# A change to a kernel

A Trainium2 kernel in raw Bass. Each change is traced through the code before it is run; then its result is given, and at the end why.

## The inputs

From the reference program:

~~~python
D_MODEL = 1024
BATCH = 1
SEQ = 512
DEPTH = 1
CHUNK = 64
QBLK = 128
N_MIXERS = 4
N_MEM = 256
ATT_HEADS = 16
ATT_HD = D_MODEL // ATT_HEADS
ML_HEADS = 4
ML_DK = D_MODEL // 2 // ML_HEADS
ML_DV = D_MODEL // ML_HEADS
GLA_HEADS = 4
GLA_DK = D_MODEL // 2 // GLA_HEADS
GLA_DV = D_MODEL // GLA_HEADS
GLA_RANK = 16
GLA_TAU = 16.0
XA_HEADS = 4
XA_HD = D_MODEL // XA_HEADS
D_FF = 2816
CONV_W = 3
DN_ALPHA = (2.0 * DEPTH) ** 0.25
DN_BETA = (8.0 * DEPTH) ** -0.25
LN_EPS = 1e-5
RMS_EPS = 1e-6
FOX_F_BIAS = 2.0
ML_F_BIAS = 3.0
SB_IN = 3 * D_MODEL
FOX_IN = 3 * D_MODEL + ATT_HEADS
ML_WIDTHS = [ML_HEADS * ML_DK, ML_HEADS * ML_DK, ML_HEADS * ML_DV, ML_HEADS * ML_DV, ML_HEADS, ML_HEADS]
GLA_WIDTHS = [GLA_HEADS * GLA_DK, GLA_HEADS * GLA_DK, GLA_HEADS * GLA_DV, GLA_HEADS * GLA_DV, GLA_RANK]
F32 = jnp.float32
HEAD_A = 64
N_HEADS_A = 8
C_A = N_HEADS_A * HEAD_A
R_DECAY = 64
R_ICLR = 64
R_VRES = 32
GN_EPS = HEAD_A * 1e-5
C_B = 512
C_C = 512
N_POOL_GROUPS = 4
def setup_inputs(seed=0):
    out = dict(first_inputs(seed))
    for name, value in second_inputs(seed + 1).items():
        if name != "x":
            out[name + "_2"] = value
    return out
def setup_inputs(seed=0):
    import zlib
    import numpy as np
    out = dict(_drawn_inputs(seed))
    spreads = {}
    factors = {'ffn_conv_b': 4.148,
     'rwkv_w_up_2': 28.766,
     'rwkv_a0_2': 4.333,
     'rwkv_k_k_2': 13.595,
     'rwkv_gn_b_2': 7.606,
     'rwkv_k_a_2': 2.693}
    for name, (base, spread) in spreads.items():
        noise = np.random.default_rng([zlib.crc32(name.encode()), seed]).standard_normal(out[name].shape)
        drawn = base * np.exp(spread * noise) if base else spread * noise
        out[name] = __import__('jax').numpy.asarray(drawn.astype(out[name].dtype))
    for name, factor in factors.items():
        out[name] = (out[name] * factor).astype(out[name].dtype)
    return out
~~~

## The kernel

This version passes the check below. Parts that the changes do not touch are left out, as marked.

~~~python
import numpy as np
from contextlib import ExitStack
import concourse.bass as bass
from concourse import mybir
F32 = mybir.dt.float32
F32R = mybir.dt.float32r
ALU = mybir.AluOpType
ACT = mybir.ActivationFunctionType
P = 128
SEQ = 512
MEM = 256
D = 1024
KB = D // P
HD_A = 64
PAIRS = D // P
XA_HEADS = 4
D_FF = 2816
FFB = D_FF // P
# ... lines 19 to 23 left out
RMS_EPS = 1e-6
# ... lines 25 to 32 left out
U0, _u = {}, 0
for _name, _n in STAGE_UNITS:
    U0[_name] = _u
    _u += _n
UNITS = _u
UNITS_OF = dict(STAGE_UNITS)
# ... lines 39 to 41 left out
EXTRA = tuple(U0["up"] + n for n in range(4)) + (U0["rwkv"] + 4, U0["rwkv"] + 5)
# ... lines 43 to 53 left out
PAIR_UNIT = [18, 21, 24, 27, 30, 33, 36, 38]
# ... lines 55 to 64 left out
VEC_WIDTHS = [("ln_g", 24), ("ln_b", 24), ("ffn_conv", 3 * 2 * FFB), ("ffn_conv_b", 2 * FFB), ("pre", 8), ("post", 8),
# ... lines 66 to 75 left out
CONST_WIDTHS = [("ident", P), ("mean", P), ("heads", P), ("strict", P),
# ... lines 77 to 83 left out
REGION = {0: (0, 512), 3: (512, 128), 1: (640, 384), 2: (1024, 256)}
SCORES = 1280
QUERIES = {3: (0, 512), 2: (512, 384), 0: (896, 128), 1: (1024, 256)}
FIRST_TURNED = {(PAIRS - 2, 1): (0, 1, 2, 3), (PAIRS - 1, 0): (3, 1, 0, 2), (PAIRS - 1, 1): (0, 1, 2, 3)}
def first_part(g, h):
# ... lines 89 to 95 stand in the diff
    with ctx:
        def sem(name):
            return ctx.enter_context(nc.semaphore(name))
        def at(name, shape, kb, dt=F32):
            assert -2 * RING <= kb and BASE + int(kb * 1024) + 4 * int(np.prod(shape[1:])) <= nc.sbuf_usable_end, name
# ... lines 101 to 105 left out
        H = at("H", [P, KB, SEQ], 32)
        x_hi = at("x_hi", [P, KB, SEQ], 48, F32R)
        x_lo = at("x_lo", [P, KB, SEQ], 64, F32R)
        Y = at("Y", [P, KB, SEQ], 80)
# ... lines 110 to 114 left out
        acc2 = at("acc2", [P, SEQ], 107.5)
        sqv = at("sqv", [P, 2, SEQ], 109.5)
        rstd = at("rstd", [P, SEQ], 113.5)
        zero = at("zero", [P, SEQ], 113.5)
        A0 = 115.5
        scratch = dict(tmp=tmp, acc=acc, acc2=acc2, sqv=sqv, rstd=rstd)
        wo_scratch = dict(tmp=at("wo_tmp", [P, 2, SEQ], A0 + 61), acc=at("wo_acc", [P, SEQ], A0 + 65),
                          acc2=at("wo_acc2", [P, SEQ], A0 + 67), sqv=at("wo_sqv", [P, 2, SEQ], A0 + 69),
                          rstd=at("wo_rstd", [P, SEQ], A0 + 73))
        def norm_tile(n, name):
            return wo_scratch[name] if n == "wo" else scratch[name]
# ... lines 126 to 153 left out
        conv = at("conv", [P, 4, SEQ], 88)
# ... lines 155 to 159 left out
        gmean = at("gmean", [P, 3], A0 + 96.25)
# ... lines 161 to 219 left out
        t_hi = [at(f"t_hi{n}", [P, QB, HS], hi, F32R) for n, (hi, lo) in enumerate(T_AT)]
        t_lo = [at(f"t_lo{n}", [P, QB, HS], lo, F32R) for n, (hi, lo) in enumerate(T_AT)]
        t_val = [at(f"t_val{n}", [P, QB, HS], lo) for n, (hi, lo) in enumerate(T_AT)]
        S_AT = (A0 + 88, 24, 28, A0 + 92)
        s_hi = [at(f"s_hi{n}", [P, UNIT // 2], kb, F32R) for n, kb in enumerate(S_AT)]
        s_lo = [at(f"s_lo{n}", [P, UNIT // 2], kb + 2, F32R) for n, kb in enumerate(S_AT)]
        s_val = [at(f"s_val{n}", [P, UNIT // 2], kb + 2) for n, kb in enumerate(S_AT)]
        gates = at("gates", [P, 4, SEQ], A0 + 80)
        bt = at("bt", [P, 4, SEQ], 105.5)
        outs = at("outs", [P, 2, KB, SEQ // 2], 48)
        ps = ctx.enter_context(nc.psum_tensor("ps", [P, 8, 512], F32))
        quarter = ps[:].rearrange("p b (q n) -> p (b q) n", n=HS)
        def s_place(n, p):
            return (0, 1 + p % 2, 3)[n]
        def LORA_BANK(part, j):
            return 4 + 2 * (j % 2) + part
# ... lines 236 to 242 stand in the diff
            return ps[:, 2 + 3 * h:5 + 3 * h, :].rearrange("p b n -> p (b n)")
        def C(name, n=P):
            return con[:, C0[name]:C0[name] + n]
        def V(name, j=0):
            return vcol[:, bass.ds(V0[name] + j, 1)]
        ident = C("ident")
# ... lines 249 to 266 left out
            return ps[:, JOINT_BANK[half][n], HALF[n % 2]]
        def acc_done(k, j):
            return BEFORE["acc_made"]["down"] + 1 + 5 * (k + 1) + j + 1
        HALF = [slice(0, SEQ // 2), slice(SEQ // 2, SEQ)]
        def xo_cols(n):
# ... lines 272 to 278 stand in the diff
        params_in = sem("params_in")
        x_in = [sem(f"x_in{a}") for a in range(len(X_PIECES))]
        con_in = sem("con_in")
        mem_in = [sem(f"mem_in{a}") for a in range(2)]
        whi_made = sem("whi_made")
        wlo_made = sem("wlo_made")
        unit_done = sem("unit_done")
        evac = sem("evac")
        x_split = sem("x_split")
        x_cast = sem("x_cast")
        zero_made = sem("zero_made")
        m_split = sem("m_split")
        mv_taken = sem("mv_taken")
        out_sent = sem("out_sent")
# ... lines 293 to 310 stand in the diff
        BEFORE = {s: {n: sum(list(c.values())[:k]) for k, n in enumerate(c)} for s, c in EACH.items()}
        NORMS = {"wo": 0, "xo": 1, "down": 2}
        var_made0 = sem("var_made0")
        msq_made = sem("msq_made")
        centred = sem("centred")
        ln_made = sem("ln_made")
        rstd_made = sem("rstd_made")
        y_made = sem("y_made")
        acc_made = sem("acc_made")
        sq_made = sem("sq_made")
        acc2_made = sem("acc2_made")
        sums_done = sem("sums_done")
        var_made = sem("var_made")
# ... lines 324 to 426 left out
        half_tile_s = sem("half_tile")
# ... lines 428 to 436 left out
        fin_s = sem("fin")
        fin0_s = sem("fin0")
        fin_p = sem("fin_p")
# ... lines 440 to 442 left out
        def _(sp):
            half = UNIT // 2
            sp.dma_start(stage[:, 0, 0:half], w[0, :, 0:half]).then_inc(first_in, 16)
            for a, (k0, k1) in enumerate(X_PIECES):
                if a == 1:
                    sp.dma_start(stage[:, 0, half:UNIT], w[0, :, half:UNIT]).then_inc(landed[0], 16)
                if a > 1:
                    sp.dma_start(stage[:, a - 1, :], w[a - 1]).then_inc(landed[a - 1], 16)
                sp.dma_start(H[:, k0:k1, :], xT[:, k0:k1, :]).then_inc(x_in[a], 16)
            sp.dma_start(con[:], const[:, 0:C0["levels"]]).then_inc(con_in, 16)
            for a in range(2):
                sp.dma_start(mem[:, 4 * a:4 * a + 4, :], memT[:, 4 * a:4 * a + 4, :]).then_inc(mem_in[a], 16)
            sp.dma_start(vcol[:], vec).then_inc(params_in, 16)
            with sp.Fori(1, U0["xo"] // RING + 1) as i:
                for j in range(RING):
                    sp.wait_ge(unit_done, RING * i + (j - RING + CREDIT + 1))
                    sp.dma_start(stage[:, j, :], w[RING * i + j]).then_inc(landed[j], 16)
            for j in range(RING):
                u, extra = U0["xo"] + RING + j, U0["up"] + j
                sp.wait_ge(unit_done, u - RING + CREDIT + 1)
                sp.dma_start(stage[:, u % RING, :], w[u]).then_inc(landed[u % RING], 16)
                sp.wait_ge(xa_pv, 2 * XA_HEADS)
                sp.dma_start(unit_stage(extra), w[extra]).then_inc(extra_in[EXTRA.index(extra) % EXTRA_PLACES], 16)
            for u in range(U0["up"] + RING, U0["up"] + 2 * RING):
                sp.wait_ge(unit_done, u - 2 * RING + CREDIT + 1)
                sp.dma_start(stage[:, u % RING, :], w[u]).then_inc(landed[u % RING], 16)
            with sp.Fori(U0["up"] // RING + 2, U0["rwkv"] // RING) as i:
                for j in range(RING):
                    sp.wait_ge(unit_done, RING * i + (j - RING + CREDIT + 1))
                    sp.dma_start(stage[:, j, :], w[RING * i + j]).then_inc(landed[j], 16)
            for u in range(U0["rwkv"], U0["rwkv"] + 2 * RING):
                if u in EXTRA:
                    sp.wait_ge(unit_done, U0["rwkv"] + CREDIT)
                    sp.dma_start(unit_stage(u), w[u]).then_inc(extra_in[EXTRA.index(u) % EXTRA_PLACES], 16)
                else:
                    sp.wait_ge(unit_done, u - RING + CREDIT + 1)
                    sp.dma_start(stage[:, u % RING, :], w[u]).then_inc(landed[u % RING], 16)
            with sp.Fori(U0["rwkv"] // RING + 2, UNITS // RING) as i:
                for j in range(RING):
                    sp.wait_ge(unit_done, RING * i + (j - RING + CREDIT + 1))
                    sp.dma_start(stage[:, j, :], w[RING * i + j]).then_inc(landed[j], 16)
            for u in range(UNITS // RING * RING, UNITS):
                sp.wait_ge(unit_done, u - RING + CREDIT + 1)
# ... lines 486 to 507 stand in the diff
            def product(out, u, slot, hi, lo, ready=None, blocks=8, k0=0, last_k=None, done=True, between=None):
                pe.wait_ge(wlo_made, 2 * u + 1)
                for k in range(blocks):
                    if k == 4:
                        pe.wait_ge(wlo_made, 2 * u + 2)
# ... lines 513 to 527 left out
            def two_products(u, hi, lo, hi_ready, lo_ready, order=None, ahead=None, banks=None):
# ... lines 529 to 540 left out
                for at_n, (n, k) in enumerate(order):
# ... lines 542 to 544 left out
                    if first_n[n] == at_n:
                        pe.wait_ge(wlo_made, 2 * (u + n) + 2)
# ... lines 547 to 563 left out
            def first_values(j):
                u = V_UNITS[0][j]
                for k in (2 * j, 2 * j + 1):
# ... lines 567 to 576 left out
                    pe.wait_ge(wlo_made, 2 * u + k % 2 + 1)
# ... lines 578 to 580 left out
            def wide_product(u, j, hi, lo, tokens, bank):
                for k in (2 * j, 2 * j + 1):
                    cols = slice((k % 2) * SEQ, (k % 2 + 1) * SEQ)
                    wh, wl = w_hi[:, u % RING, cols], w_lo[:, u % RING, cols]
                    pe.wait_ge(wlo_made, 2 * u + k % 2 + 1)
# ... lines 586 to 632 left out
            def both_scores(g):
                pe.wait_ge(evac, K_TAKEN[g] + CREDIT)
                for part, (k, q) in enumerate(((k_hi, q_hi), (k_hi, q_lo), (k_lo, q_hi))):
# ... lines 636 to 645 left out
            def turn_shares(g, h):
                pe.wait_ge(sb_w, NS * (2 * g + h) + NS)
                for j in FIRST_TURNED[g, h] if (g, h) in FIRST_TURNED else range(NS):
                    for i in range(j, NS):
                        to, of = REGION[j][0] + (i - j) * P, QUERIES[i][0] + j * P
                        mm = pe.transpose(scores(h)[:, to:to + P], share[h][:, of:of + P], ident)
# ... lines 652 to 670 left out
            last = PAIRS - 1
            for g in range(last):
                pair(g)
            both_scores(last)
            def wo_sums():
                for n, (made, key, src) in enumerate(((acc_made, "acc_made", "acc"), (acc2_made, "acc2_made", "acc2"))):
                    pe.wait_ge(made, KB + BEFORE[key]["wo"])
                    pe.matmul(ps[:, 2 + n, :], C("mean"), norm_tile("wo", src)[:], start=True, stop=True).then_inc(sums_done, 1)
            def tiles(n, hi, lo, hi_ready, lo_ready, order=None, ahead=None, evacuated=True):
                if evacuated:
# ... lines 681 to 721 stand in the diff
                if n == "out":
                    if t > 2:
                        pe.wait_ge(evac, t - 2 + (EV0[n] + CREDIT))
                elif n == "wo":
                    if t in WO_READ:
                        pe.wait_ge(y_made, WO_READ[t] + BEFORE["y_made"]["wo"] + CREDIT)
                elif t != 2:
                    pe.wait_ge(y_made, t + (BEFORE["y_made"][n] + CREDIT - 1))
                bank = OUT_BANK(t) if n == "out" else WO_BANKS[t] if n == "wo" else 6 if t == 2 else u % 2
# ... lines 731 to 735 left out
            pe.wait_ge(sb_o, last)
            tiles("wo", o_rows, o_rows_lo, lambda k: (sb_o, k + 1), lambda k: (sb_o, k + 1),
                  [(n, k) for n in range(3) for k in range(7)] + [(n, 7) for n in range(3)],
                  {12: lambda: turn_shares(last, 0), 14: lambda: pe.wait_ge(sb_first_soft, 2),
                   17: lambda: turn_shares(last, 1), 18: lambda: pv(last, 2)}, evacuated=False)
            pe.wait_ge(y_made, 5 + BEFORE["y_made"]["wo"] + CREDIT)
            mem_product(U0["mem"], 4, between={4: wo_sums})
            mem_product(U0["mem"] + 1, 5)
            def xa_scores(h):
                if h >= 1:
                    pe.wait_ge(xa_exp, NS * h)
                pe.wait_ge(evac, EV0["xq"] + CREDIT + 2 * h + 2)
                pe.wait_ge(xa_split, XA_KEYS[h])
                for n, (q, k) in enumerate(((xq_hi, mk_hi), (xq_hi, mk_lo), (xq_lo, mk_hi))):
# ... lines 750 to 757 left out
            def xa_turn(h):
# ... lines 759 to 761 left out
                for m in range(MEM // P):
                    for t in range(NS):
                        mm = pe.transpose(ps[:, 4 + m, t * P:(t + 1) * P], prob[:, h % 2, t, m * P:(m + 1) * P], ident)
                    mm.then_inc(xa_turned, 1)
            def xa_values(h):
# ... lines 767 to 770 left out
                for d in range(2):
                    cols = slice((2 * h + d) * P, (2 * h + d + 1) * P)
                    for n, (v, p) in enumerate(((mv_lo, pT_hi), (mv_hi, pT_hi), (mv_hi, pT_lo))):
# ... lines 774 to 779 left out
            for h in range(XA_HEADS):
# ... lines 781 to 783 left out
                for d in range(2 if h else 0):
                    u = U0["xq"] + 2 * h + d
                    pe.wait_ge(evac, EV0["xq"] + 2 * h + d + CREDIT - 1)
# ... lines 787 to 792 left out
            def xo_sums(half, parts=range(2)):
                for n in parts:
                    made, src, bank = ((acc_made, acc, XO_MEAN[half]), (acc2_made, acc2, XO_VAR[half]))[n]
                    pe.wait_ge(made, BEFORE["acc_made" if n == 0 else "acc2_made"]["xo"] + 8 + 2 * half)
                    pe.matmul(ps[:, bank, HALF[half]], C("mean"), src[:, HALF[half]], start=True, stop=True).then_inc(sums_done, 1)
            def xo_half(t, half, between):
                u, o = U0["xo"] + t, ps[:, XO_BANK[half][t], HALF[half]]
                for k in range(KB):
                    if not half and k % 4 == 0:
                        pe.wait_ge(wlo_made, 2 * u + 1 + k // 4)
# ... lines 803 to 808 left out
                mm.then_inc(unit_done if half else half_tile_s, 1)
            pe.wait_ge(evac, EV0["xo"] + CREDIT)
# ... lines 811 to 814 left out
                tile("xo", t, o_rows, o_rows_lo)
# ... lines 816 to 820 left out
            def halves(u0, banks, key, half, order, ahead):
                first_n = {n: order.index((n, k)) for n, k in reversed(order)}
                first_k = {k: order.index((n, k)) for n, k in reversed(order)}
                def low(at_n):
                    n, k = order[at_n]
                    if first_k[k] == at_n:
                        pe.wait_ge(x_ready, KB * half + k + 1 + BEFORE["x_ready"][key])
# ... lines 828 to 831 left out
                for at_n, (n, k) in enumerate(order):
# ... lines 833 to 835 left out
                    if first_n[n] == at_n and not half:
                        pe.wait_ge(wlo_made, 2 * u + 1)
                    if k == 4 and not half:
                        pe.wait_ge(wlo_made, 2 * u + 2)
                    if first_k[k] == at_n:
                        pe.wait_ge(xhi_made, KB * half + k + 1 + BEFORE["xhi_made"][key])
# ... lines 842 to 851 left out
            pe.wait_ge(evac, EV0["up"] + CREDIT)
# ... lines 853 to 876 left out
            down_tile(0, U0["down"], 0, first=True)
            pe.wait_ge(ff_conv, UP_BANKS + 2 * FFB)
            pe.wait_ge(evac, EV0["down"] + CREDIT)
            down_tile(1, U0["down"] + DOWN_UNITS, 1)
            for t in range(2, KB - 1):
                pe.wait_ge(y_made, t + (BEFORE["y_made"]["down"] + CREDIT - 1))
                down_tile(t, U0["down"] + DOWN_UNITS * t, t % 2)
            def joint_sums():
                for n, (at_n, src) in enumerate(((MU, acc), (VAR, acc2), (GB, acc5), (GY, acc4), (ROOT2, acc3))):
                    pe.wait_ge(acc_made, acc_done(KB - 1, (0, 2, 1, 3, 4)[n]))
                    pe.matmul(joint_place(0, at_n), C("mean"), src[:, HALF[0]], start=True, stop=True).then_inc(sums_done, 1)
# ... lines 888 to 891 left out
            def joint_late(src, table):
                for at_n, m in table:
                    pe.matmul(joint_place(1, at_n), m, src, start=False, stop=True, skip_group_check=True).then_inc(sums_done, 1)
# ... lines 895 to 897 left out
            def joint_square_sums():
                pe.wait_ge(sq_made, BEFORE["sq_made"]["down"] + KB + 1)
                joint_late(sqv[:, (KB - 1) % 2, HALF[1]], ((VAR, C("mean")), (ROOT2, mean_g[:, 0, :])))
            def down_half(half):
                for c in range(DOWN_UNITS):
                    u = U0["down"] + DOWN_UNITS * (KB - 1) + c
                    for k in range(min(8, FFB - 8 * c)):
                        if not half and k % 4 == 0:
                            pe.wait_ge(wlo_made, 2 * u + 1 + k // 4)
# ... lines 907 to 916 left out
                if not half:
                    mm.then_inc(half_tile_s, 1)
            pe.wait_ge(acc_made, BEFORE["acc_made"]["down"] + 1)
            pe.matmul(ps[:, 2, 0:3 * KB], C("mean"), gcol[:, 0:3, :].rearrange("p a n -> p (a n)"), start=True, stop=True).then_inc(sums_done, 1)
# ... lines 921 to 932 left out
            pe.wait_ge(evac, EV0["rwkv"] + CREDIT)
# ... lines 934 to 1321 left out
        def _(act):
# ... lines 1323 to 1376 left out
            def pair(g):
                u, last = PAIR_UNIT[g], g == PAIRS - 1
# ... lines 1379 to 1409 left out
                act.activation(norm_tile(n, "sqv")[:, p, :], Y[:, k, :], ACT.Square).then_inc(sq_made, 1)
# ... lines 1411 to 1421 left out
                act.activation(norm_tile(n, "rstd")[:], norm_tile(n, "rstd")[:], ACT.Ln).then_inc(ln_made, 1)
                act.wait_ge(ln_made, 1 + BEFORE["ln_made"][n])
                act.activation(ps[:, 3, :], norm_tile(n, "rstd")[:], ACT.Exp, scale=-0.5).then_inc(rstd_made, 1)
# ... lines 1425 to 1433 left out
            tiles("wo")
# ... lines 1435 to 1439 left out
            def xa_soft(h):
# ... lines 1441 to 1443 left out
                for t in range(NS):
                    act.activation(prob[:, h % 2, t, :], ps[:, 2 + t // 2, (t % 2) * MEM:(t % 2 + 1) * MEM], ACT.Exp,
                                   bias=soft_max[:, h, t:t + 1], scale=float(D // XA_HEADS) ** -0.5,
# ... lines 1447 to 1511 left out
            def ff_taken(t, i=0):
# ... lines 1513 to 1515 left out
                act.activation(conv[:, t % UP_BANKS, :], ps[:, t % UP_BANKS, :], ACT.Identity,
                               scale=V("ffn_conv", (4 + t % 2) * FFB + p),
                               bias=V("ffn_conv_b", (t % 2) * FFB + p)).then_inc(evac, 1)
# ... lines 1519 to 1566 left out
            def h_made_of(half, k):
                act.wait_ge(normed, KB * half + k + 1 + BEFORE["normed"]["down"])
                act.activation(H[:, k, HALF[half]], Y[:, k, HALF[half]], ACT.Identity,
                               bias=V("ln_b", KB * NORMS["down"] + k)).then_inc(h_made, 1)
# ... lines 1571 to 1635 left out
            for j in range(CA):
                act.wait_ge(rw_sig_s, SIG_MADE(1, j))
                act.activation(rw_f[:, j, :], rw_a[:, j, :], ACT.Identity, bias=oka[:, j:j + 1],
                               scale=V("k_a", j)).then_inc(rw_f_s, 1)
# ... lines 1640 to 1651 left out
            act.activation(rw_ld[:], rw_ld[:], ACT.Exp, scale=DECAY).then_inc(rw_e_s, 1)
            act.activation(gfac[:], gfac[:], ACT.Exp, scale=DECAY).then_inc(rw_e_s, 1)
# ... lines 1654 to 1657 left out
            act.activation(rw_n[64:128, 1::2, :], ps[0:64, 5:8:2, :], ACT.Ln, bias=tiny[0:64]).then_inc(rw_sqrt_s, 1)
            act.wait_ge(rw_sqrt_s, 1)
            act.activation(rw_n[:], rw_n[:], ACT.Exp, scale=-0.5).then_inc(rw_sqrt_s, 1)
# ... lines 1661 to 1765 left out
            def conv_taken(j):
                t, c = j // 4, j % 4
                act.wait_ge(unit_done, U0["conv"] + j + CREDIT + 1)
# ... lines 1769 to 1786 left out
            for j in range(CA):
                act.activation(rw_L[:, j, :], rw_L[:, j, :], ACT.Identity, bias=V("gn_b", j)).then_inc(gn_act_s, 1)
            act.wait_ge(gn_mm_s, 1)
            act.activation(g_mu[:], ps[:, 4:8, :], ACT.Copy, scale=1.0 / HD_A).then_inc(gn_act_s, 1)
# ... lines 1791 to 1795 left out
            act.activation(g_rs[:], g_rs[:], ACT.Ln).then_inc(gn_act_s, 1)
            act.wait_ge(gn_act_s, CA + 4)
            act.activation(g_rs[:], g_rs[:], ACT.Exp, scale=-0.5).then_inc(gn_act_s, 1)
# ... lines 1799 to 1855 left out
            def first_step():
                b = U0["branch"]
# ... lines 1858 to 1871 left out
            def step(m, p):
                b, g = U0["branch"] + 3 * p, 2 * (m % 2)
# ... lines 1874 to 1901 left out
            def merged_hi(k):
                act.wait_ge(br_sum_s, k + (2 * KB + 2))
                act.activation(mg_hi[:, k, :], Y[:, k, :], ACT.Copy).then_inc(mg_hi_made_s, 1)
# ... lines 1905 to 1907 left out
                    if k >= 0:
                        merged_hi(k)
            for k in range(KB - 2, KB):
                merged_hi(k)
# ... lines 1912 to 1918 stand in the diff
                act.activation(sqv[:, j % 2, :], ps[:, OUT_BANK(j), :], ACT.Square).then_inc(sq_made, 1)
# ... lines 1920 to 1945 stand in the diff
                for part in parts:
                    cols = slice(part * UNIT // 2, (part + 1) * UNIT // 2)
                    pool.wait_ge(whi_made, 2 * step * i + (2 * b + part + 1))
                    pool.tensor_tensor(unit_lo(b)[:, cols], unit_stage(b)[:, cols], unit_hi(b)[:, cols].bitcast(F32),
                                       ALU.subtract).then_inc(wlo_made, 1)
# ... lines 1951 to 1957 left out
            def split_x(n):
                with pool.Fori(0, KB) as k:
                    pool.wait_ge(h_made, k + 1 + BEFORE["h_made"][n])
                    pool.wait_ge(xhi_made, k + 1 + BEFORE["xhi_made"][n])
                    pool.tensor_tensor(x_lo[:, k, :], H[:, k, :], x_hi[:, k, :].bitcast(F32),
                                       ALU.subtract).then_inc(x_ready, 1)
            splits(U0["wo"] + AHEAD, KB + 1)
            split_x("wo")
# ... lines 1966 to 1969 left out
            def up_x_lo(half, k):
                pool.wait_ge(h_made, KB * half + k + 1 + BEFORE["h_made"]["xo"])
                pool.wait_ge(xhi_made, KB * half + k + 1 + BEFORE["xhi_made"]["xo"])
                pool.tensor_tensor(x_lo[:, k, HALF[half]], H[:, k, HALF[half]], x_hi[:, k, HALF[half]].bitcast(F32),
# ... lines 1974 to 1979 left out
            def ff_low(p, slot):
                pool.wait_ge(ff_hi, p + 1)
                pool.tensor_tensor(f_lo[:, p, :], conv[:, slot, :], f_hi[:, p, :].bitcast(F32),
# ... lines 1983 to 2081 left out
            for j in range(16):
                split_lo(U0["conv"] + AHEAD + j)
# ... lines 2084 to 2099 left out
            def pair_lo(p, n):
                u, part, after = ((0, 0, 3), (1, 1, 1), (0, 1, 4), (1, 0, 2))[n]
                b = U0["branch"] + 3 * p
# ... lines 2103 to 2105 left out
                pool.tensor_tensor(w_lo[:, slot, cols], stage[:, slot, cols], w_hi[:, slot, cols].bitcast(F32),
                                   ALU.subtract).then_inc(wlo_made, 1)
# ... lines 2108 to 2110 left out
            for p in range(2 * QB):
                if p == 0:
                    pool_lo(CA - 1)
                else:
                    split_lo(U0["branch"] + 3 * p + 2)
                pair_los(p + 1)
            def merged_lo(k):
                pool.wait_ge(mg_hi_made_s, k + 1)
                pool.tensor_tensor(mg_lo[:, k, :], Y[:, k, :], mg_hi[:, k, :].bitcast(F32),
                                   ALU.subtract).then_inc(mg_ready_s, 1)
            for m in range(4):
                split_lo(U0["branch"] + 24 + 3 * m + 2)
# ... lines 2123 to 2128 left out
                    if k >= 0:
                        merged_lo(k)
            for k in range(KB - 2, KB):
                merged_lo(k)
            split_lo(U0["out"] + 2)
# ... lines 2134 to 2140 stand in the diff
        def _(dve):
            chain = [0]
            def link(ins):
                chain[0] += 1
                ins.then_inc(link_s, 1)
                dve.wait_ge(link_s, chain[0])
            dve.memset(zero[:], 0.0).then_inc(zero_made, 1)
            for a, (k0, k1) in enumerate(X_PIECES):
                at_a = slice(k0, k1)
                dve.wait_ge(x_cast, k1)
                dve.tensor_tensor(x_lo[:, at_a, :], H[:, at_a, :], x_hi[:, at_a, :].bitcast(F32), ALU.subtract).then_inc(x_split, 1)
# ... lines 2152 to 2174 left out
            link(dve.tensor_copy(self_one[:, SEQ - P:SEQ], ident))
# ... lines 2176 to 2227 left out
            def add(n, k, p):
# ... lines 2229 to 2236 left out
                total, sq = ps[:, WO_ACC2, :], norm_tile(n, "sqv")[:, p, :]
                dve.wait_ge(sq_made, k + (1 + BEFORE["sq_made"][n]))
                if k:
                    dve.wait_ge(acc2_made, k + BEFORE["acc2_made"][n])
                    ins = dve.tensor_tensor(total if k < KB - 1 else norm_tile(n, "acc2")[:], total, sq, ALU.add)
                else:
                    ins = dve.tensor_copy(total, sq)
                ins.then_inc(acc2_made, 1)
            def add_square(n, k, p):
                dve.wait_ge(sq_made, k + (1 + BEFORE["sq_made"][n]))
                dve.wait_ge(acc2_made, k + (1 + BEFORE["acc2_made"][n]))
                dve.tensor_tensor(norm_tile(n, "acc2")[:], norm_tile(n, "acc2")[:], norm_tile(n, "sqv")[:, p, :], ALU.add).then_inc(acc2_made, 1)
            def centre(n, k):
                dve.tensor_tensor(Y[:, k, :], Y[:, k, :], ps[:, 2, :], ALU.subtract).then_inc(centred, 1)
            def scale(n, k):
# ... lines 2252 to 2254 left out
            def norm(n):
                dve.wait_ge(msq_made, 1 + BEFORE["msq_made"][n])
                dve.wait_ge(sums_done, 2 + BEFORE["sums_done"][n])
# ... lines 2258 to 2260 left out
                dve.tensor_scalar(norm_tile(n, "rstd")[:], ps[:, 3, :], LN_EPS, None, ALU.max).then_inc(var_made, 1)
                for k in range(3):
                    centre(n, k)
                dve.wait_ge(rstd_made, 1 + BEFORE["rstd_made"][n])
# ... lines 2265 to 2268 left out
            tiles("wo")
# ... lines 2270 to 2295 left out
            def xa_parts(h):
                two = slice(2 * h, 2 * h + 2)
                if h == 0:
                    dve.wait_ge(evac, EV0["xq"] + CREDIT)
                link(dve.tensor_copy(mk_hi[:, two, :], mem_k[:, two, :]))
                dve.tensor_tensor(mk_lo[:, two, :], mem_k[:, two, :], mk_hi[:, two, :].bitcast(F32), ALU.subtract).then_inc(xa_split, 1)
                for d in range(2):
                    dve.wait_ge(evac, EV0["xq"] + CREDIT + 2 * h + d + 1)
# ... lines 2304 to 2314 left out
            def xo_y(n):
# ... lines 2316 to 2320 left out
                else:
                    if half:
                        dve.wait_ge(unit_done, U0["xo"] + k + 1 + CREDIT)
                    else:
                        dve.wait_ge(half_tile_s, k - 5)
# ... lines 2326 to 2338 left out
            def xo_add_square(n):
                cols = xo_cols(n)
                total, sq = ps[:, XO_ACC2, cols], sqv[:, n % 2, cols]
                dve.wait_ge(sq_made, n + (1 + BEFORE["sq_made"]["xo"]))
                if n:
                    dve.wait_ge(acc2_made, n + BEFORE["acc2_made"]["xo"])
# ... lines 2345 to 2347 left out
                ins.then_inc(acc2_made, 1)
            def xo_variance(half):
                cols, v = HALF[half], ps[:, XO_VAR[half], HALF[half]]
                dve.wait_ge(msq_made, half + 1 + BEFORE["msq_made"]["xo"])
                dve.wait_ge(sums_done, 2 * half + 2 + BEFORE["sums_done"]["xo"])
# ... lines 2353 to 2355 left out
                dve.tensor_scalar(rstd[:, cols], v, LN_EPS, None, ALU.max).then_inc(var_made, 1)
# ... lines 2357 to 2359 left out
            def xo_scale(half, k):
                y = Y[:, k, HALF[half]]
                dve.wait_ge(rstd_made, half + 1 + BEFORE["rstd_made"]["xo"])
# ... lines 2363 to 2398 left out
            with dve.Fori(0, FFB // 2) as i:
                for j in range(UP_BANKS):
                    p = 2 * i + j // 2
                    tap = lambda c: V("ffn_conv", (2 * c + j % 2) * FFB + p)
                    dve.wait_ge(evac, UP_BANKS * i + (EV0["up"] + j + CREDIT + 1))
# ... lines 2404 to 2429 left out
            def joint_add(k, cols, n):
                y, sq = Y[:, k, cols], sqv[:, k % 2, cols]
# ... lines 2432 to 2515 left out
            dve.wait_ge(rstd_made, 3 + BEFORE["rstd_made"]["down"])
# ... lines 2517 to 2524 left out
            def shift(t):
                dst = rw_rk[:, t - 1, :] if 1 <= t <= 8 else rw_vz[:, t - 9, :] if t else lora[:]
                dve.wait_ge(evac, t + (EV0["rwkv"] + CREDIT + 1))
# ... lines 2528 to 2626 left out
            def conv_out(t):
                B, Cc, Uu = (cb[:, t % 2, n, :] for n in range(3))
                tap = lambda n: V("conv_w", n * CA + t)
                dve.wait_ge(evac, EV0["conv"] + 4 * t + 3 + CREDIT)
# ... lines 2631 to 2637 left out
                dve.wait_ge(evac, EV0["conv"] + 4 * t + 4 + CREDIT)
# ... lines 2639 to 2694 left out
            def pool_out(j):
                B = cb[:, j % 2, :, :]
                dve.wait_ge(pl_mm_s, j + 1)
                dve.wait_ge(evac, EV0["pool"] + 2 * j + 2 + CREDIT)
# ... lines 2699 to 2701 left out
            for j in range(CA):
                src = cb[:, j % 2, 0, :]
                dve.wait_ge(evac, EV0["pool"] + 2 * j + 1 + CREDIT)
# ... lines 2705 to 2716 left out
            def pair_sums(p):
                u = U0["branch"] + 3 * p
# ... lines 2719 to 2740 left out
            def gate_out2(p):
                g1 = gates[:, 2 * (p % 2) + 1, :].rearrange("p (h n) -> p h n", n=HS)
                dve.wait_ge(unit_done, U0["branch"] + 3 * p + 2 + CREDIT)
                dve.tensor_tensor(g1, g1, quarter[:, 4:5, :].to_broadcast([P, 2, HS]), ALU.add).then_inc(st_out_s, 1)
            pool_out(CA - 1)
            def taken(p):
                b, m = U0["branch"] + 3 * p, p % QB
                dve.wait_ge(unit_done, b + 2 + CREDIT + 1)
                if p == 0:
                    dve.wait_ge(pl_lo_s, CA)
                    dve.memset(Y[:], 0.0).then_inc(br_sum_s, 1)
                for d in range(2):
                    g = 2 * (m % 2) + d
                    dve.wait_ge(evac, EV0["branch"] + 2 * p + d + 1 + CREDIT)
# ... lines 2755 to 2757 left out
                    dve.tensor_tensor(Y[:, 2 * m + d, :], Y[:, 2 * m + d, :], bt[:, g, :], ALU.add).then_inc(br_sum_s, 1)
            for p in range(3 * QB):
                if p:
                    gate_out(p)
                if p < 3 * QB - 1:
                    pair_sums(p + 1)
                if p:
                    gate_out2(p)
# ... lines 2766 to 2791 stand in the diff
_INS = ["w", "xT", "memT", "vec", "const", "small", "pool_count"]
def lay_out(i):
    def in_tiles(a):
        k, n = a.shape
        return a.reshape(k // P, P, n // P, P).transpose(2, 1, 0, 3).reshape(n // P, P, k)
# ... lines 2797 to 2803 left out
    down = in_tiles(f(i["ffn_down"])[0])
    down = np.concatenate([down, np.zeros((KB, P, 2 * P), down.dtype)], 2)
    down = down.reshape(KB, P, DOWN_UNITS, UNIT).transpose(0, 2, 1, 3).reshape(KB * DOWN_UNITS, P, UNIT)
# ... lines 2807 to 2843 left out
    out = dict(w=w, xT=act(f(i["x"])[0]), memT=act(f(i["mem"])[0]), vec=vec, const=const, small=small, pool_count=count)
# ... lines 2845 to 2853 left out
    args.append(nc.dram_tensor("outT", (P, 2, KB, SEQ // 2), _mybir.dt.float32, kind="ExternalOutput").ap())
# ... lines 2855 to 2858 left out
~~~

## The check

Each version is built for the chip and then run in the instruction-level simulator with its race detector on. The run must end, and the outputs must be finite and agree with the reference within bounds. A version can fail by a data race, a semaphore race, a deadlock, NaN or inf, wrong values, a read of memory that it has not written, or a refusal by the build. The simulator fills memory that was never written with NaN and refuses most reads of bytes that still belong to an earlier tile.

## Change 1, to the kernel above

~~~diff
--- before.py
+++ after.py
@@ -89,7 +89,8 @@
     return slice(0, SEQ) if FIRST_TURNED[g, h][0] == 0 else slice(SEQ, 2 * SEQ)
 QB = KB // 2
 HS = SEQ // 2
-PE_TILES, POOL_TILES, DVE_TILES = (1, 3, 5), (0, 2, 4), (6, 7)
+PE_TILES, POOL_TILES, DVE_TILES = (1, 3, 5), (4, 0, 2), (6, 7)
+LAST_PARTS = ((KB - 2, 0), (KB - 1, 0), (KB - 2, 1), (KB - 1, 1))
 OUT_PLACE = PE_TILES + POOL_TILES + DVE_TILES
 def build_block(nc, w, xT, memT, vec, const, small, pool_count, outT):
     ctx = ExitStack()
@@ -236,7 +237,7 @@
         def SIG_MADE(part, j):
             return 4 * (j // 2) + 2 * part + j % 2 + 1
         def OUT_BANK(t):
-            return (U0["out"] + (0, 1, 0, 0, 1, 0, 0, 1)[t]) % 2 if t not in (2, 5) else 2
+            return (1, 0, 2)[t % 3]
         def together(c, l):
             return l == 4 and c < NS - 1 or c > 0 and l in (2, 3)
         def scores(h):
@@ -272,7 +273,8 @@
             half = XO_PARTS[n][1]
             return slice(0, SEQ) if half is None else HALF[half]
         SUM_BANK = [3, 5]
-        ADD_BANK = [[2, 6, 7], [0, 1, 4]]
+        LAST_BANK = [1, 0, 6, 4]
+        ADD_BANK = [0, 1, 2]
         first_in = sem("first_in")
         landed = [sem(f"landed{j}") for j in range(RING)]
         extra_in = [sem(f"extra_in{j}") for j in range(EXTRA_PLACES)]
@@ -293,18 +295,18 @@
         EV0 = {}
         n_ev = 0
         for name, n in (("sb", 22), ("wo", 0), ("mem", 2), ("xq", 8), ("xo", 0), ("up", 44), ("down", 0),
-                        ("rwkv", 17), ("conv", 16), ("pool", 8), ("branch", 24), ("out", 9)):
+                        ("rwkv", 17), ("conv", 16), ("pool", 8), ("branch", 24), ("out", 10)):
             EV0[name] = n_ev
             n_ev += n
         CREDIT = 2
         EACH = {"msq_made": dict(wo=1, xo=2, down=4), "var_made0": dict(wo=1, xo=2, down=2),
                 "centred": dict(wo=KB, xo=2 * KB, down=2 * KB), "h_made": dict(wo=KB, xo=2 * KB, down=2 * KB),
                 "ln_made": dict(wo=1, xo=2, down=4, out=2), "rstd_made": dict(wo=1, xo=2, down=4, out=2),
-                "var_made": dict(wo=1, xo=2, down=4, out=2),
+                "var_made": dict(wo=1, xo=2, down=4, out=1),
                 "y_made": dict(wo=KB + CREDIT, xo=KB + 2 + CREDIT, down=KB + 1 + CREDIT),
                 "acc_made": dict(wo=KB, xo=KB + 2, down=1 + 5 * (KB + 1)),
-                "acc2_made": dict(wo=KB, xo=KB + 2, out=KB),
-                "sq_made": dict(wo=KB, xo=KB + 2, down=KB + 1, out=KB + 1),
+                "acc2_made": dict(wo=KB, xo=KB + 2, out=KB + 1),
+                "sq_made": dict(wo=KB, xo=KB + 2, down=KB + 1, out=KB + 2),
                 "sums_done": dict(wo=2, xo=4, down=11, out=2),
                 "normed": dict(wo=KB, xo=2 * KB, down=2 * KB), "xhi_made": dict(wo=KB, xo=2 * KB, pre=2 * KB),
                 "x_ready": dict(wo=KB, xo=2 * KB, pre=2 * KB)}
@@ -486,22 +488,19 @@
                 sp.dma_start(stage[:, u % RING, :], w[u]).then_inc(landed[u % RING], 16)
             def send(half, first, n):
                 sp.dma_start(outT[:, half, first:first + n, :], outs[:, half, first:first + n, :]).then_inc(out_sent, 16)
-            sp.wait_ge(fin_p, 1)
-            send(0, 3, 1)
             sp.wait_ge(fin_p, 3)
-            send(0, 4, 2)
+            send(0, 3, 3)
             sp.wait_ge(fin_s, 1)
+            send(0, 0, 3)
+            sp.wait_ge(fin_s, 2)
             send(0, 6, 2)
-            sp.wait_ge(evac, EV0["out"] + KB + 1 + CREDIT + 3)
-            send(0, 0, 3)
             sp.wait_ge(fin_p, 5)
-            send(1, 3, 2)
-            sp.wait_ge(evac, EV0["out"] + KB + 1 + CREDIT + 5)
+            send(1, 4, 2)
+            sp.wait_ge(evac, EV0["out"] + KB + 2 + CREDIT + 2)
             send(1, 0, 2)
-            sp.wait_ge(fin_p, 6)
-            sp.wait_ge(fin_s, 2)
-            send(1, 5, 3)
-            sp.wait_ge(out_sent, 16 * 8)
+            sp.wait_ge(fin_s, 3)
+            send(1, 6, 2)
+            sp.wait_ge(out_sent, 16 * 7)
         @block.tensor
         def _(pe):
             pe.sem_inc(unit_done, CREDIT)
@@ -681,41 +680,38 @@
                     pe.wait_ge(evac, EV0[n] + CREDIT)
                 banks = WO_BANKS if n == "wo" else None
                 two_products(U0[n], hi, lo, hi_ready, lo_ready, order, ahead, banks)
-                for t in range(3 if n == "wo" else 2, KB - 1):
+                for t in range(3 if n == "wo" else 2, KB - (2 if n == "out" else 1)):
                     tile(n, t, hi, lo)
                 if n == "out":
                     last_halves(hi, lo)
                     return
                 tile(n, KB - 1, hi, lo)
             def last_halves(hi, lo):
-                u = U0["out"] + KB - 1
-                pe.wait_ge(evac, KB - 1 + (EV0["out"] + CREDIT - 1))
-                pe.wait_ge(wlo_made, 2 * u + 2)
-                for half in range(2):
-                    bank = 4 if half else u % 2
+                for n, (t, half) in enumerate(LAST_PARTS):
+                    u, o = U0["out"] + t, ps[:, LAST_BANK[n], HALF[0]]
+                    if not half:
+                        pe.wait_ge(evac, EV0["out"] + CREDIT + t - 2)
+                        pe.wait_ge(wlo_made, 2 * u + 2)
                     for k in range(KB):
-                        if half and k == 3:
+                        if n == 2 and k == 2:
                             half_sums(0)
                         wh, wl = w_hi[:, u % RING, k * P:(k + 1) * P], w_lo[:, u % RING, k * P:(k + 1) * P]
-                        o = ps[:, bank, HALF[0]]
                         pe.matmul(o, wl, hi(k)[:, HALF[half]], start=(k == 0), stop=False)
                         pe.matmul(o, wh, lo(k)[:, HALF[half]], start=False, stop=False)
                         mm = pe.matmul(o, wh, hi(k)[:, HALF[half]], start=False, stop=(k == KB - 1))
                     mm.then_inc(unit_done if half else half_tile_s, 1)
                 half_sums(1)
-                for half in range(2):
-                    if half:
-                        pe.wait_ge(evac, KB + 1 + (EV0["out"] + CREDIT))
-                    for n, k in enumerate(PE_TILES):
-                        pe.matmul(ps[:, ADD_BANK[half][n], HALF[0]], ident, H[:, k, HALF[half]], start=True, stop=False)
-                    for n, k in enumerate(PE_TILES):
-                        pe.wait_ge(fin0_s, KB // 2 * half + k // 2 + 1)
-                        pe.matmul(ps[:, ADD_BANK[half][n], HALF[0]], ident, Y[:, k, HALF[half]], start=False, stop=True).then_inc(sums_done, 1)
+                pe.wait_ge(evac, EV0["out"] + CREDIT + KB)
+                for n, k in enumerate(PE_TILES):
+                    pe.matmul(ps[:, ADD_BANK[n], HALF[0]], ident, H[:, k, HALF[1]], start=True, stop=False)
+                for n, k in enumerate(PE_TILES):
+                    pe.wait_ge(fin0_s, KB // 2 + k // 2 + 1)
+                    pe.matmul(ps[:, ADD_BANK[n], HALF[0]], ident, Y[:, k, HALF[1]], start=False, stop=True).then_inc(sums_done, 1)
             def half_sums(half):
                 o = ps[:, SUM_BANK[half], HALF[0]]
-                pe.wait_ge(acc2_made, KB + BEFORE["acc2_made"]["out"])
+                pe.wait_ge(acc2_made, KB + half + BEFORE["acc2_made"]["out"])
                 pe.matmul(o, C("mean"), acc2[:, HALF[half]], start=True, stop=False)
-                pe.wait_ge(sq_made, KB + half + BEFORE["sq_made"]["out"])
+                pe.wait_ge(sq_made, KB + 2 * half + BEFORE["sq_made"]["out"])
                 pe.matmul(o, C("mean"), sqv[:, (KB - 1) % 2, HALF[half]], start=False, stop=True).then_inc(sums_done, 1)
             def tile(n, t, hi, lo, between=None):
                 u = U0[n] + t
@@ -1912,7 +1908,7 @@
             act.preload_act_table_set("natural_log_exp_and_others")
             split_hi(U0["out"] + 2)
             split_hi(U0["out"] + 3)
-            for j in range(KB - 1):
+            for j in range(KB - 2):
                 b = U0["out"] + j
                 act.wait_ge(unit_done, b + CREDIT + 1)
                 act.wait_ge(acc2_made, j + BEFORE["acc2_made"]["out"])
@@ -1920,26 +1916,27 @@
                 act.activation(Y[:, j, :], ps[:, OUT_BANK(j), :], ACT.Identity, scale=V("post", j)).then_inc(evac, 1)
                 if j and b + AHEAD < UNITS:
                     split_hi(b + AHEAD)
-            last = U0["out"] + KB - 1
-            act.wait_ge(acc2_made, KB - 1 + BEFORE["acc2_made"]["out"])
-            for half in range(2):
+            for n, (t, half) in enumerate(LAST_PARTS):
                 if half:
-                    act.wait_ge(unit_done, last + CREDIT + 1)
+                    act.wait_ge(unit_done, U0["out"] + t + CREDIT + 1)
                 else:
-                    act.wait_ge(half_tile_s, 4)
-                o, cols = ps[:, 4 if half else last % 2, HALF[0]], HALF[half]
-                act.activation(sqv[:, (KB - 1) % 2, cols], o, ACT.Square).then_inc(sq_made, 1)
-                act.activation(Y[:, KB - 1, cols], o, ACT.Identity, scale=V("post", KB - 1)).then_inc(evac, 1)
-                act.wait_ge(var_made, half + 1 + BEFORE["var_made"]["out"])
-                act.activation(rstd[:, cols], rstd[:, cols], ACT.Ln).then_inc(ln_made, 1)
-                act.wait_ge(ln_made, half + 1 + BEFORE["ln_made"]["out"])
-                act.activation(ps[:, SUM_BANK[half], HALF[0]], rstd[:, cols], ACT.Exp, scale=-0.5).then_inc(rstd_made, 1)
-            for half in range(2):
-                for n, k in enumerate(PE_TILES):
-                    act.wait_ge(sums_done, 2 + BEFORE["sums_done"]["out"] + 3 * half + n + 1)
-                    act.activation(outs[:, half, n, :], ps[:, ADD_BANK[half][n], HALF[0]], ACT.Copy).then_inc(evac, 1)
-            act.wait_ge(evac, EV0["out"] + KB + 1 + CREDIT + 6)
-            act.dma_start(outT[:, 1, 2:3, :], outs[:, 1, 2:3, :]).then_inc(out_sent, 16)
+                    act.wait_ge(half_tile_s, 4 + n)
+                    act.wait_ge(acc2_made, t + BEFORE["acc2_made"]["out"])
+                o, cols = ps[:, LAST_BANK[n], HALF[0]], HALF[half]
+                act.activation(sqv[:, t % 2, cols], o, ACT.Square).then_inc(sq_made, 1)
+                act.activation(Y[:, t, cols], o, ACT.Identity, scale=V("post", t)).then_inc(evac, 1)
+                if t == KB - 1:
+                    act.wait_ge(var_made, 1 + BEFORE["var_made"]["out"])
+                    act.wait_ge(sums_done, half + 1 + BEFORE["sums_done"]["out"])
+                    act.activation(rstd[:, cols], ps[:, SUM_BANK[half], HALF[0]], ACT.Ln, bias=gmean[:, 2:3]).then_inc(ln_made, 1)
+                    act.wait_ge(ln_made, half + 1 + BEFORE["ln_made"]["out"])
+                    act.activation(ps[:, SUM_BANK[half], HALF[0]], rstd[:, cols], ACT.Exp, scale=-0.5).then_inc(rstd_made, 1)
+            for n, k in enumerate(PE_TILES):
+                act.wait_ge(sums_done, 2 + BEFORE["sums_done"]["out"] + n + 1)
+                act.activation(outs[:, 1, n, :], ps[:, ADD_BANK[n], HALF[0]], ACT.Copy).then_inc(evac, 1)
+            act.wait_ge(fin_p, 6)
+            act.wait_ge(evac, EV0["out"] + KB + 2 + CREDIT + 3)
+            act.dma_start(outT[:, 1, 2:4, :], outs[:, 1, 2:4, :]).then_inc(out_sent, 16)
         @block.gpsimd
         def _(pool):
             def split_lo(b, i=0, step=0, parts=range(2)):
@@ -2134,7 +2131,7 @@
             for j in range(KB - AHEAD):
                 split_lo(U0["out"] + j + AHEAD)
             for half in range(2):
-                for n, k in enumerate(POOL_TILES):
+                for n, k in sorted(enumerate(POOL_TILES), key=lambda nk: nk[1]):
                     pool.wait_ge(fin0_s, KB // 2 * half + k // 2 + 1)
                     pool.tensor_tensor(outs[:, half, 3 + n, :], H[:, k, HALF[half]], Y[:, k, HALF[half]], ALU.add).then_inc(fin_p, 1)
         @block.vector
@@ -2766,26 +2763,31 @@
                 if p < 3 * QB - 1:
                     pair_sum_los(p + 1)
                 taken(p)
+            dve.memset(gmean[:, 2:3], RMS_EPS).then_inc(var_made, 1)
             dve.memset(acc2[:], 0.0).then_inc(acc2_made, 1)
             with dve.Fori(0, KB // 2 - 1) as i:
                 for j in range(2):
                     add_square("out", 2 * i + j, j)
-            add_square("out", KB - 2, 0)
-            def half_variance(half):
-                dve.wait_ge(sums_done, half + 1 + BEFORE["sums_done"]["out"])
-                dve.tensor_scalar(rstd[:, HALF[half]], ps[:, SUM_BANK[half], HALF[0]], RMS_EPS, None, ALU.add).then_inc(var_made, 1)
+            def add_last_square(half):
+                cols, sq = HALF[half], sqv[:, (KB - 2) % 2, HALF[half]]
+                dve.wait_ge(sq_made, KB - 1 + 2 * half + BEFORE["sq_made"]["out"])
+                dve.wait_ge(acc2_made, KB - 1 + half + BEFORE["acc2_made"]["out"])
+                dve.tensor_tensor(acc2[:, cols], acc2[:, cols], sq, ALU.add).then_inc(acc2_made, 1)
             def last_scale(half, i):
                 two = slice(2 * i, 2 * i + 2)
                 dve.tensor_tensor(Y[:, two, HALF[half]], Y[:, two, HALF[half]],
                                   ps[:, SUM_BANK[half], HALF[0]].unsqueeze(1).to_broadcast([P, 2, SEQ // 2]), ALU.mult).then_inc(fin0_s, 1)
-            half_variance(0)
+            add_last_square(0)
             for half in range(2):
-                dve.wait_ge(evac, EV0["out"] + KB + half + CREDIT)
+                dve.wait_ge(evac, EV0["out"] + KB + 2 * half + CREDIT)
                 dve.wait_ge(rstd_made, half + 1 + BEFORE["rstd_made"]["out"])
                 for i in range(KB // 2):
-                    if half == 0 and i == KB // 2 - 1:
-                        half_variance(1)
+                    if half == 0 and i == KB // 2 - 2:
+                        add_last_square(1)
                     last_scale(half, i)
+                if half == 0:
+                    dve.wait_ge(fin0_s, KB // 2 - 1)
+                    dve.tensor_tensor(outs[:, 0, 0:3, :], H[:, 1:6:2, HALF[0]], Y[:, 1:6:2, HALF[0]], ALU.add).then_inc(fin_s, 1)
                 dve.wait_ge(fin0_s, KB // 2 * (half + 1))
                 two = slice(KB - 2, KB)
                 dve.tensor_tensor(outs[:, half, two, :], H[:, two, HALF[half]], Y[:, two, HALF[half]], ALU.add).then_inc(fin_s, 1)
~~~

### Trace

1. Hunks in order.
 - `POOL_TILES` becomes (4, 0, 2), so `OUT_PLACE` is (1,3,5,4,0,2,6,7). `LAST_PARTS` is (6,0),(7,0),(6,1),(7,1).
 - `OUT_BANK(t)` becomes `(1, 0, 2)[t % 3]`. `LAST_BANK` is [1,0,6,4] and `ADD_BANK` is banks 0,1,2.
 - Counts: evac out 10, `var_made` out 1, `acc2_made` out 9, `sq_made` out 10.
 - SP: six sends, new waits, final wait 16*7.
 - PE: tiles 2..5 whole, then four half parts; adds on PE for half 1 only.
 - ACT: six whole tiles, four parts, Ln straight from PSUM with bias `gmean[:, 2:3]`, three copies, one DMA of two slots.
 - Pool: adds sorted by tile.
 - DVE: memset of `gmean`, a split last square, and one add into `outs[:, 0, 0:3, :]`.

2. Does the new `OUT_BANK` agree with tiles 0 and 1, made by `two_products` in left-out lines? The old function gave U0%2 and (U0+1)%2 there. With odd U0["out"] the old list is 1,0,2,1,0,2,1,0, exactly the new one for t=0..5. The base's value depends on `STAGE_UNITS`, which is left out. The weight loops and `u = U0["xo"] + RING + j` fit RING 4 with rwkv on a multiple of 4. If stages have one unit per evacuation (17, 16, 8) and branch has 36, out is at 77 past it, odd. The parity fits but is not printed.

3. Banks on PE. Tile 3 waits evac 1 (relative to EV0+CREDIT), freeing bank 1; tile 4 waits 2 for bank 0; tile 5 waits 3 for bank 2. Part (6,0) uses bank 1 and waits evac 4, so tile 3 has been read. Part (7,0) uses bank 0 and waits 5, so tile 4 has been read. Bank 4 was the old last-half bank.

4. Bank 6 is newly used by (6,1), without its own wait. Could branch readers still be on it? PE has passed evac 5, so ACT's earlier work is complete. ACT's tile 4 had waited `acc2_made` 4, and the acc2 memset stands behind all of DVE's `taken` work. GpSimd has no PSUM access. The old readers are finished.

5. Semaphore values for the squares. Memset gives acc2 1; the Fori over i=0..2 adds tiles 0..5, reaching 7. ACT (6,0) waits acc2 6: tile 4 is added, so `sqv[0]` is free. (7,0) waits 7: tile 5 is added, so `sqv[1]` is free. `half_tile_s` stood at 3 (two from xo, one from down, matching the old wait of 4); the new waits are 4 and 5. `add_last_square(0)` waits sq 7 and acc2 7, making 8. `half_sums(0)` waits acc2 8 and sq 8, which is (7,0). `add_last_square(1)` waits sq 9, which is (6,1), and makes 9. `half_sums(1)` waits 9 and 10. Both totals equal the new constants 9 and 10.

6. Deadlock on the first half? ACT at (7,0) issues Square and Identity before waiting `sums_done` 1. PE finishes (7,0), runs two k of (6,1), then `half_sums(0)`; its needs come from squares already issued and from `add_last_square(0)`, placed before DVE's evac wait. ACT then goes on to (6,1). DVE's wait for sq 9 before `last_scale(0, 2)` needs only PE's (6,1). No cycle results. The sums use bank 3 while bank 6 holds an open group. The Trainium skill's PSUM page says a first matmul clears bits of its own bank only, so the partial sum survives.

7. Do the parts overwrite something live? ACT writes `sqv` and `Y` tile 6 in half 1 while DVE reads half 0; columns are disjoint. DVE updates `acc2` half 1 and PE's first sum reads half 0; disjoint too. Tile 4's full read of `sqv[0]` ended before acc2 6.

8. Ln now reads `ps[:, SUM_BANK[half], HALF[0]]` with a [P,1] fp32 SBUF bias, legal on ScalarE. The memset brings `var_made` to BEFORE+1 (7+1), which ACT waits for in both halves. `sums_done` is waited at half+1. Result log(sum + 1e-6) equals the former add followed by Ln. Exp into the same bank comes after the `ln_made` wait at half+1. `rstd` is written only by ACT here, and its earlier DVE uses are closed by the `var_made` wait.

9. Is `gmean[:, 2:3]` safe to overwrite? It is inside [P, 3]. The file shows it at A0+96.25, past the `S_AT` tiles, which end at A0+96. Its earlier readers and any tile sharing those bytes are in left-out lines. DVE has already waited through the branch stage when it writes, and no printed line reads it later except the bias.

10. DVE scaling. Half 0 waits evac 8: tiles 0..5 plus (6,0) and (7,0). `fin0_s` counts 1..4. The new add waits `fin0_s` 3, covering Y tiles 0..5, and takes 1:6:2, that is 1,3,5, matching slots 0..2. Half 1 waits evac 10, all parts, and `rstd_made` 2.

11. PE adds wait evac 8: bank 1 and bank 0 were read by (6,0) and (7,0), bank 2 by tile 5. The Y matmuls wait `fin0_s` 5, 6, 7 for k=1,3,5, each pair scaled. `sums_done` goes to 3,4,5 and ACT waits those values. DVE reads bank 5 meanwhile, another bank.

12. Pool order is k=0 to slot 4, k=2 to slot 5, k=4 to slot 3, waiting `fin0_s` 1,2,3 then 5,6,7. `fin_p` 3 covers slots 3..5 of half 0; 5 covers slots 4,5 of half 1; 6 covers slot 3. SP sends (0,3..5), (0,0..2) at `fin_s` 1, (0,6..7) at 2, (1,4..5), (1,0..1) at evac 12, (1,6..7) at `fin_s` 3. ACT sends (1,2..3) after `fin_p` 6 and evac 13. All sixteen slots go once; seven DMAs give 112. The host undoes `OUT_PLACE` in left-out lines.

13. `outs` is written while PE may still read merged operands for half 1. In the code before, Pool too wrote `outs` half 0 (slots 3..5) from `fin0_s` 1 on with nothing ordering it behind the last half's matmuls, and that code passes the race detector, so the operands likely lie elsewhere than `outs`.

14. Weights: ACT's split at j=1..4 reaches out+5..out+8-1 when AHEAD is 3 (the initial splits are out+2 and out+3, so j=1 gives out+4 and j=4 gives out+7). The range of 6 still contains j=4. The late `unit_done` of tile 6 gates no load, since the last unit needs only an earlier occupant done. (The figure out+5 above is corrected to out+4.)

15. No fault is found on any printed line. The riskiest accesses are bank 6, closed by PE's evac wait behind ACT's `acc2_made` wait, and the reused `gmean` column, closed for its reader by `act.wait_ge(var_made, 1 + BEFORE["var_made"]["out"])`. The remaining doubt is what else lies at those bytes and the base's parity. The forecast is a pass.

Verdict before the run: it passes the check (chance of passing: 84 in 100).

### Result

The version passed the check. It also gave the right result on a Trainium2 chip.

## Why change 1 passed

A near version failed with a data race:

~~~text
PsumBankConflict: PSUM bank conflict (core 0): Activation READ(ps) and the earlier PE WRITE(ps) both use PSUM bank 0, partitions 0-31, and nothing orders them: the earlier instruction is PE instruction #7746 and engine Activation is only synchronized with PE instructions through #7743.
Prior Instruction I-8464 :  PE Matmult out=[dt.float32@ps_set:[[4096, 128], [1, 512]]] in=[dt.float32r@mg_lo_176_set+3584:[[4096, 128], [1, 512]], dt.float32r@w_hi_51_set+2944:[[4096, 128], [1, 128]]] start_tensor_calc=False stop_tensor_calc=True tile_size=(128, 128) tile_position=(0, 0)  update:S[unit_done]++1
[cut]
~~~

From that version to this one:

~~~diff
--- before.py
+++ after.py
@@ -238,5 +238,5 @@
             return 4 * (j // 2) + 2 * part + j % 2 + 1
         def OUT_BANK(t):
-            return (0, 1, 2)[t % 3]
+            return (1, 0, 2)[t % 3]
         def together(c, l):
             return l == 4 and c < NS - 1 or c > 0 and l in (2, 3)
@@ -274,5 +274,5 @@
             return slice(0, SEQ) if half is None else HALF[half]
         SUM_BANK = [3, 5]
-        LAST_BANK = [0, 1, 6, 4]
+        LAST_BANK = [1, 0, 6, 4]
         ADD_BANK = [0, 1, 2]
         first_in = sem("first_in")
~~~

The place most easily broken is where tiles 0 and 1 of the last product lie. `two_products` makes them with `banks` None, in banks set by the unit's parity. The replaced formula, `(U0["out"] + (0, 1, ...)[t]) % 2`, shows this; the lines inside `two_products` are left out. `U0["out"]` is odd, so tile 0 is in bank 1 and tile 1 in bank 0. `return (1, 0, 2)[t % 3]` makes ACT read those banks.

The near version had `(0, 1, 2)`. After tile 0's `unit_done`, ACT read bank 0, where PE was still writing tile 1. The message fits: the PE write is the final matmul (`stop_tensor_calc=True`) with `w_hi` offset 2944 = 2·1024 + 7·128, so ring slot 2, k = 7, an even unit, in bank 0. ACT is ordered only through PE #7743, not #7746. That the reader is tile 0's is likely; its instruction is cut.

`LAST_BANK = [1, 0, 6, 4]` must turn with it. Part (6,0) waits only for four evacuations, which frees tile 3's bank 1; tile 4 may still be in bank 0. The old `[0, 1, 6, 4]` kept with the new `OUT_BANK` would leave that pair unordered (not run).

The rule, that two engines on one bank and quadrant must be ordered, is in the message and the skill's PSUM page.

The trace in hindsight. Step 2 decided it: it asked whether `OUT_BANK` agrees with the first two tiles and found 1,0,2,1,0,2 for odd `U0["out"]`. Step 3 closed the reuse of banks 1 and 0 with the right counts. Step 14 corrects its own out+5 to out+4. Step 2's parity rested on the left-out `STAGE_UNITS`; the near message's slot 2 agrees with its 77 units past a multiple of four. Steps 9 (sharers of `gmean`'s bytes), 12 (host order) and 13 (merged operands, argued from the earlier code passing) rested on left-out lines. The pass in the simulator and the right result on the chip settle these in practice.

To carry over. When a table of PSUM banks is rewritten for a loop whose first tiles are placed by other code, compute that code's banks with the real base parity, then check each later part's bank against the evacuation count it waits for.
